# Differential attention: issue sequence of the row-tiled score matmuls in the PSUM score strip

A Trainium2 kernel in Tile, reviewed for correctness before it was run.

## The reference

~~~python
import math
import jax, jax.numpy as jnp
from jax import lax
import numpy as np
D_MODEL = 1024
BATCH = 1
SEQ = 1024
DEPTH = 2
CTX_LEN = 256
GRID_W = 64
N_MIXERS = 3
EPS = 1e-6
D_FF = 4 * D_MODEL
ATTN_HEADS = 8
ATTN_HD = D_MODEL // ATTN_HEADS // 2
ATTN_VD = 2 * ATTN_HD
QK_COLS = ATTN_HEADS * 2 * ATTN_HD
V_COLS = ATTN_HEADS * ATTN_VD
Q_BLOCK = 128
ROPE_BASE = 10000.0
S5_GROUP = 16
S5_GROUPS = D_MODEL // S5_GROUP
S5_STATE = 64
S5_CHUNK = 128
LRU_BW = 256
LRU_WIDTH = ((4 * D_MODEL // 3 + LRU_BW - 1) // LRU_BW) * LRU_BW
LRU_BLOCKS = LRU_WIDTH // LRU_BW
LRU_C = 8.0
CONV_W = 4
CONV_LEFT = 2
kernel_name = "hybrid_diffattn_s5_rglru_ctxprefix"
def rmsnorm(x, g):
    xf = x.astype(jnp.float32)
    y = xf * lax.rsqrt(jnp.mean(xf * xf, axis=-1, keepdims=True) + EPS)
    return (y * g.astype(jnp.float32)).astype(x.dtype)
def _linear_combine(left, right):
    a_l, b_l = left
    a_r, b_r = right
    return a_l * a_r, a_r * b_l + b_r
def axial_rope(row, col):
    n_freq = ATTN_HD // 4
    inv = ROPE_BASE ** (-jnp.arange(n_freq, dtype=jnp.float32) / n_freq)
    ang = jnp.concatenate([row[:, None].astype(jnp.float32) * inv,
                           col[:, None].astype(jnp.float32) * inv], axis=-1)
    return jnp.cos(ang), jnp.sin(ang)
def apply_rope(t, cos, sin):
    half = ATTN_HD // 2
    tf = t.astype(jnp.float32)
    t1, t2 = tf[..., :half], tf[..., half:]
    cs = cos[:, None, None, :]
    sn = sin[:, None, None, :]
    out = jnp.concatenate([t1 * cs - t2 * sn, t1 * sn + t2 * cs], axis=-1)
    return out.astype(t.dtype)
def diff_attention(h_lat, h_ctx, w_qkv, w_o, lam_vecs, subln_g, lambda_init, rope, need_ctx):
    bsz, seq, _ = h_lat.shape
    cos, sin = rope
    scale = ATTN_HD ** -0.5
    def heads_qk(t):
        return t.reshape(t.shape[0], t.shape[1], ATTN_HEADS, 2, ATTN_HD)
    def heads_v(t):
        return t.reshape(t.shape[0], t.shape[1], ATTN_HEADS, ATTN_VD)
    q_l, k_l, v_l = jnp.split(jnp.einsum('btd,de->bte', h_lat, w_qkv), [QK_COLS, 2 * QK_COLS], axis=-1)
    q_l = apply_rope(heads_qk(q_l), cos, sin) * scale
    k_l = apply_rope(heads_qk(k_l), cos, sin)
    k_c, v_c = jnp.split(jnp.einsum('btd,de->bte', h_ctx, w_qkv[:, QK_COLS:]), [QK_COLS], axis=-1)
    k_c, v_c = heads_qk(k_c), heads_v(v_c)
    k_all = jnp.concatenate([k_c, k_l], axis=1)
    v_all = jnp.concatenate([v_c, heads_v(v_l)], axis=1)
    lf = lam_vecs.astype(jnp.float32)
    lam = jnp.exp(jnp.sum(lf[0] * lf[1])) - jnp.exp(jnp.sum(lf[2] * lf[3])) + lambda_init
    def attend(q, k, v):
        s = jnp.einsum('bqhcd,bkhcd->bhcqk', q, k).astype(jnp.float32)
        p = jax.nn.softmax(s, axis=-1)
        w = p[:, :, 0] - lam * p[:, :, 1]
        o = jnp.einsum('bhqk,bkhe->bqhe', w.astype(v.dtype), v)
        return rmsnorm(o, subln_g) * (1.0 - lambda_init)
    n_blocks = seq // Q_BLOCK
    qb = jnp.moveaxis(q_l.reshape(bsz, n_blocks, Q_BLOCK, ATTN_HEADS, 2, ATTN_HD), 1, 0)
    o_l = lax.map(lambda qq: attend(qq, k_all, v_all), qb)
    o_l = jnp.moveaxis(o_l, 0, 1).reshape(bsz, seq, V_COLS)
    y_lat = jnp.einsum('bte,ed->btd', o_l, w_o)
    y_ctx = None
    if need_ctx:
        q_c = heads_qk(jnp.einsum('btd,de->bte', h_ctx, w_qkv[:, :QK_COLS])) * scale
        o_c = attend(q_c, k_c, v_c).reshape(bsz, h_ctx.shape[1], V_COLS)
        y_ctx = jnp.einsum('bte,ed->btd', o_c, w_o)
    return y_lat, y_ctx
def s5_discretize(a_re, a_im, b_re, b_im, log_dt):
    lam = lax.complex(a_re.astype(jnp.float32), a_im.astype(jnp.float32))
    dt = jnp.exp(log_dt.astype(jnp.float32))[:, None]
    lam_bar = jnp.exp(lam * dt)
    b_mat = lax.complex(b_re.astype(jnp.float32), b_im.astype(jnp.float32))
    b_bar = ((lam_bar - 1.0) / lam)[..., None] * b_mat
    return lam_bar, b_bar
def s5_scan(u, lam_bar, b_bar, c_mat, h0):
    bsz, t_len, _ = u.shape
    n_chunks = t_len // S5_CHUNK
    ug = u.astype(jnp.float32).reshape(bsz, n_chunks, S5_CHUNK, S5_GROUPS, S5_GROUP)
    ug = jnp.moveaxis(ug, 1, 0)
    a = jnp.broadcast_to(lam_bar, (bsz, S5_CHUNK, S5_GROUPS, S5_STATE))
    def step(h, uc):
        bu = jnp.einsum('gpc,btgc->btgp', b_bar, uc.astype(jnp.complex64))
        a_cum, hs = lax.associative_scan(_linear_combine, (a, bu), axis=1)
        hs = hs + a_cum * h[:, None]
        y = jnp.real(jnp.einsum('gcp,btgp->btgc', c_mat, hs))
        return hs[:, -1], y
    h_last, ys = lax.scan(step, h0, ug)
    return jnp.moveaxis(ys, 0, 1).reshape(bsz, t_len, D_MODEL), h_last
def s5_mixer(h_lat, h_ctx, a_re, a_im, b_re, b_im, c_re, c_im, log_dt, d_skip, w_glu, need_ctx):
    bsz = h_lat.shape[0]
    lam_f, b_f = s5_discretize(a_re[0], a_im[0], b_re[0], b_im[0], log_dt[0])
    lam_b, b_b = s5_discretize(a_re[1], a_im[1], b_re[1], b_im[1], log_dt[1])
    c_f = lax.complex(c_re[0].astype(jnp.float32), c_im[0].astype(jnp.float32))
    c_b = lax.complex(c_re[1].astype(jnp.float32), c_im[1].astype(jnp.float32))
    zeros = jnp.zeros((bsz, S5_GROUPS, S5_STATE), jnp.complex64)
    y_cf, h_cf = s5_scan(h_ctx, lam_f, b_f, c_f, zeros)
    y_cb, h_cb = s5_scan(h_ctx[:, ::-1], lam_b, b_b, c_b, zeros)
    y_lf, _ = s5_scan(h_lat, lam_f, b_f, c_f, h_cf)
    y_lb, _ = s5_scan(h_lat[:, ::-1], lam_b, b_b, c_b, h_cb)
    d32 = d_skip.astype(jnp.float32)
    def glu(y, h):
        g = jax.nn.gelu(y.astype(h.dtype))
        o1, o2 = jnp.split(jnp.einsum('btd,de->bte', g, w_glu), 2, axis=-1)
        return o1 * jax.nn.sigmoid(o2)
    y_lat = glu(y_lf + y_lb[:, ::-1] + d32 * h_lat.astype(jnp.float32), h_lat)
    y_ctx = glu(y_cf + y_cb[:, ::-1] + d32 * h_ctx.astype(jnp.float32), h_ctx) if need_ctx else None
    return y_lat, y_ctx
def depthwise_conv(u, w, b):
    out = lax.conv_general_dilated(u, w[:, None, :], window_strides=(1,),
                                   padding=[(CONV_LEFT, CONV_W - 1 - CONV_LEFT)],
                                   dimension_numbers=('NWC', 'WIO', 'NWC'),
                                   feature_group_count=u.shape[-1])
    return out + b
def rglru_mixer(h_lat, h_ctx, w_in, conv_w, conv_b, w_gate, b_gate, a_param, w_out, need_ctx):
    bsz = h_lat.shape[0]
    def branches(h):
        gate_in, rec_in = jnp.split(jnp.einsum('btd,de->bte', h, w_in), 2, axis=-1)
        return jax.nn.gelu(gate_in), depthwise_conv(rec_in, conv_w, conv_b)
    def gate_terms(u, d):
        t_len = u.shape[1]
        ub = u.reshape(bsz, t_len, LRU_BLOCKS, LRU_BW)
        g = jnp.einsum('btnh,knhe->kbtne', ub, w_gate[d]).reshape(2, bsz, t_len, LRU_WIDTH)
        g = g.astype(jnp.float32) + b_gate[d][:, None, None, :].astype(jnp.float32)
        r = jax.nn.sigmoid(g[0])
        ig = jax.nn.sigmoid(g[1])
        log_a = -LRU_C * r * jax.nn.softplus(-a_param[d].astype(jnp.float32))
        a = jnp.exp(log_a)
        b = jnp.sqrt(-jnp.expm1(2.0 * log_a)) * (ig * u.astype(jnp.float32))
        return a, b
    def run(ab, h0):
        a_cum, hs = lax.associative_scan(_linear_combine, ab, axis=1)
        return hs + a_cum * h0[:, None, :]
    g_c, u_c = branches(h_ctx)
    g_l, u_l = branches(h_lat)
    zeros = jnp.zeros((bsz, LRU_WIDTH), jnp.float32)
    hc_f = run(gate_terms(u_c, 0), zeros)
    hc_b = run(gate_terms(u_c[:, ::-1], 1), zeros)
    hl_f = run(gate_terms(u_l, 0), hc_f[:, -1])
    hl_b = run(gate_terms(u_l[:, ::-1], 1), hc_b[:, -1])
    y_lat = jnp.einsum('bte,ed->btd', (hl_f + hl_b[:, ::-1]).astype(g_l.dtype) * g_l, w_out)
    y_ctx = None
    if need_ctx:
        y_ctx = jnp.einsum('bte,ed->btd', (hc_f + hc_b[:, ::-1]).astype(g_c.dtype) * g_c, w_out)
    return y_lat, y_ctx
def sqrelu_mlp(h, w1, w2):
    return jnp.einsum('btf,fd->btd', jnp.square(jax.nn.relu(jnp.einsum('btd,df->btf', h, w1))), w2)
def setup_inputs(seed: int = 0) -> dict:
    key = jax.random.key(seed)
    ks = iter(jax.random.split(key, 40))
    f32 = jnp.float32
    def nrm(shape, scale):
        return jax.random.normal(next(ks), shape, f32) * scale
    n_a = len(range(0, DEPTH, N_MIXERS))
    n_b = len(range(1, DEPTH, N_MIXERS))
    n_c = len(range(2, DEPTH, N_MIXERS))
    x = nrm((BATCH, SEQ, D_MODEL), 1.0)
    c = nrm((BATCH, D_MODEL), 1.0)
    ctx = nrm((BATCH, CTX_LEN, D_MODEL), 1.0)
    c_ctx = nrm((D_MODEL,), 1.0)
    ada_w = nrm((DEPTH, D_MODEL, 6 * D_MODEL), 0.5 * D_MODEL ** -0.5)
    ada_b = nrm((DEPTH, 6 * D_MODEL), 0.01)
    norm_g = 1.0 + nrm((DEPTH, 4, D_MODEL), 0.01)
    mlp_w1 = nrm((DEPTH, D_MODEL, D_FF), D_MODEL ** -0.5)
    mlp_w2 = nrm((DEPTH, D_FF, D_MODEL), D_FF ** -0.5)
    attn_w_qkv = nrm((n_a, D_MODEL, 2 * QK_COLS + V_COLS), D_MODEL ** -0.5)
    attn_w_o = nrm((n_a, V_COLS, D_MODEL), V_COLS ** -0.5)
    attn_lambda = nrm((n_a, 4, ATTN_HD), 0.1)
    attn_subln = 1.0 + nrm((n_a, ATTN_VD), 0.01)
    s5_a_re = -0.5 + nrm((n_b, 2, S5_GROUPS, S5_STATE), 0.01)
    s5_a_im = jnp.pi * jnp.arange(S5_STATE, dtype=f32) * jnp.ones((n_b, 2, S5_GROUPS, 1), f32)
    s5_b_re = nrm((n_b, 2, S5_GROUPS, S5_STATE, S5_GROUP), (2 * S5_GROUP) ** -0.5)
    s5_b_im = nrm((n_b, 2, S5_GROUPS, S5_STATE, S5_GROUP), (2 * S5_GROUP) ** -0.5)
    s5_c_re = nrm((n_b, 2, S5_GROUPS, S5_GROUP, S5_STATE), S5_STATE ** -0.5)
    s5_c_im = nrm((n_b, 2, S5_GROUPS, S5_GROUP, S5_STATE), S5_STATE ** -0.5)
    s5_log_dt = jax.random.uniform(next(ks), (n_b, 2, S5_GROUPS), f32, math.log(1e-3), math.log(1e-1))
    s5_d = nrm((n_b, D_MODEL), 1.0)
    s5_w_glu = nrm((n_b, D_MODEL, 2 * D_MODEL), D_MODEL ** -0.5)
    lru_w_in = nrm((n_c, D_MODEL, 2 * LRU_WIDTH), D_MODEL ** -0.5)
    lru_conv_w = nrm((n_c, CONV_W, LRU_WIDTH), CONV_W ** -0.5)
    lru_conv_b = nrm((n_c, LRU_WIDTH), 0.01)
    lru_w_gate = nrm((n_c, 2, 2, LRU_BLOCKS, LRU_BW, LRU_BW), LRU_BW ** -0.5)
    lru_b_gate = nrm((n_c, 2, 2, LRU_WIDTH), 0.01)
    a0 = jax.random.uniform(next(ks), (n_c, 2, LRU_WIDTH), f32, 0.9, 0.999)
    s = a0 ** (1.0 / LRU_C)
    lru_a_param = jnp.log(s) - jnp.log1p(-s)
    lru_w_out = nrm((n_c, LRU_WIDTH, D_MODEL), LRU_WIDTH ** -0.5)
    return {"x": x, "c": c, "ctx": ctx, "c_ctx": c_ctx,
            "ada_w": ada_w, "ada_b": ada_b, "norm_g": norm_g, "mlp_w1": mlp_w1, "mlp_w2": mlp_w2,
            "attn_w_qkv": attn_w_qkv, "attn_w_o": attn_w_o, "attn_lambda": attn_lambda, "attn_subln": attn_subln,
            "s5_a_re": s5_a_re, "s5_a_im": s5_a_im, "s5_b_re": s5_b_re, "s5_b_im": s5_b_im,
            "s5_c_re": s5_c_re, "s5_c_im": s5_c_im, "s5_log_dt": s5_log_dt, "s5_d": s5_d, "s5_w_glu": s5_w_glu,
            "lru_w_in": lru_w_in, "lru_conv_w": lru_conv_w, "lru_conv_b": lru_conv_b, "lru_w_gate": lru_w_gate,
            "lru_b_gate": lru_b_gate, "lru_a_param": lru_a_param, "lru_w_out": lru_w_out}
def reference(x, c, ctx, c_ctx, ada_w, ada_b, norm_g, mlp_w1, mlp_w2,
              attn_w_qkv, attn_w_o, attn_lambda, attn_subln,
              s5_a_re, s5_a_im, s5_b_re, s5_b_im, s5_c_re, s5_c_im, s5_log_dt, s5_d, s5_w_glu,
              lru_w_in, lru_conv_w, lru_conv_b, lru_w_gate, lru_b_gate, lru_a_param, lru_w_out):
    seq = x.shape[1]
    rows = seq // GRID_W
    row = jnp.repeat(jnp.arange(rows), GRID_W)
    col = jnp.tile(jnp.arange(GRID_W), rows)
    rope = axial_rope(row, col)
    xc = ctx
    sc = jax.nn.silu(c)
    scc = jax.nn.silu(c_ctx)
    for i in range(DEPTH):
        need_ctx = i < DEPTH - 1
        mod_l = (jnp.einsum('bd,de->be', sc, ada_w[i]) + ada_b[i])[:, None, :]
        mod_c = jnp.einsum('d,de->e', scc, ada_w[i]) + ada_b[i]
        sh1, s1, g1, sh2, s2, g2 = jnp.split(mod_l, 6, axis=-1)
        csh1, cs1, cg1, csh2, cs2, cg2 = jnp.split(mod_c, 6, axis=-1)
        h_lat = rmsnorm(x, norm_g[i, 0]) * (1.0 + s1) + sh1
        h_ctx = rmsnorm(xc, norm_g[i, 0]) * (1.0 + cs1) + csh1
        kind, j = i % N_MIXERS, i // N_MIXERS
        if kind == 0:
            lambda_init = 0.8 - 0.6 * math.exp(-0.3 * i)
            y_lat, y_ctx = diff_attention(h_lat, h_ctx, attn_w_qkv[j], attn_w_o[j], attn_lambda[j],
                                          attn_subln[j], lambda_init, rope, need_ctx)
        elif kind == 1:
            y_lat, y_ctx = s5_mixer(h_lat, h_ctx, s5_a_re[j], s5_a_im[j], s5_b_re[j], s5_b_im[j],
                                    s5_c_re[j], s5_c_im[j], s5_log_dt[j], s5_d[j], s5_w_glu[j], need_ctx)
        else:
            y_lat, y_ctx = rglru_mixer(h_lat, h_ctx, lru_w_in[j], lru_conv_w[j], lru_conv_b[j], lru_w_gate[j],
                                       lru_b_gate[j], lru_a_param[j], lru_w_out[j], need_ctx)
        x = x + g1 * rmsnorm(y_lat, norm_g[i, 1])
        h = rmsnorm(x, norm_g[i, 2]) * (1.0 + s2) + sh2
        x = x + g2 * rmsnorm(sqrelu_mlp(h, mlp_w1[i], mlp_w2[i]), norm_g[i, 3])
        if need_ctx:
            xc = xc + cg1 * rmsnorm(y_ctx, norm_g[i, 1])
            hc = rmsnorm(xc, norm_g[i, 2]) * (1.0 + cs2) + csh2
            xc = xc + cg2 * rmsnorm(sqrelu_mlp(hc, mlp_w1[i], mlp_w2[i]), norm_g[i, 3])
    return x
_drawn_inputs = setup_inputs
def setup_inputs(seed=0):
    import zlib
    import numpy as np
    out = dict(_drawn_inputs(seed))
    spreads = {}
    factors = {'norm_g': 7.039, 'attn_lambda': 3.057, 'attn_subln': 8.0, 's5_a_re': 8.0}
    for name, (base, spread) in spreads.items():
        noise = np.random.default_rng([zlib.crc32(name.encode()), seed]).standard_normal(out[name].shape)
        drawn = base * np.exp(spread * noise) if base else spread * noise
        out[name] = __import__('jax').numpy.asarray(drawn.astype(out[name].dtype))
    for name, factor in factors.items():
        out[name] = (out[name] * factor).astype(out[name].dtype)
    return out
~~~

## The kernel before

This version passed the check below.

Parts that the change does not touch are left out, as marked.

~~~python
import numpy as np
import concourse.bass as bass
import concourse.tile as tile
from concourse import mybir
F32 = mybir.dt.float32
F32R = mybir.dt.float32r
I32 = mybir.dt.int32
AF = mybir.ActivationFunctionType
ALU = mybir.AluOpType
AX = mybir.AxisListType
KB = 256
EPS = 1e-6
TILE_KW = {"schedule_with_timeline_sim": True}
def rope_tables():
    inv = np.float32(10000.0) ** (-np.arange(16, dtype=np.float32) / np.float32(16))
    tok = np.arange(1024)
    ang = np.concatenate(
        [(tok // 64).astype(np.float32)[:, None] * inv, (tok % 64).astype(np.float32)[:, None] * inv], 1
    )
    cos, sin = np.cos(ang).astype(np.float32), np.sin(ang).astype(np.float32)
    order = tok.reshape(4, 32, 4, 2).transpose(0, 3, 2, 1).reshape(-1)
    cos, sin = cos[order].T, sin[order].T
    return np.concatenate([cos] * 4, 0), np.concatenate([-sin, sin, -sin, sin], 0)
TWO_PI = 2.0 * np.pi
PI_IN = float(np.float32(3.1415925))
CW = [6.28125, float(np.float32(TWO_PI - 6.28125)), float(TWO_PI - 6.28125 - float(np.float32(TWO_PI - 6.28125)))]
LN2 = [0.693359375, float(np.log(2.0) - 0.693359375)]
MAGIC = 12582912.0
PHASE = float(np.float32(2.0**32 / TWO_PI))
UNPHASE = float(np.nextafter(np.float32(TWO_PI / 2.0**32), np.float32(0)))
CONSTS = {
    "dmask": np.tile(np.eye(16, dtype=np.float32), (8, 1)),
# ... lines 33 to 42 left out
def bcast(ap, axis, n):
    dims = [list(d) for d in ap.ap]
    dims.insert(axis, [0, n])
    return bass.AP(ap.tensor, ap.offset, dims)
class Ring:
    def __init__(self, items):
# ... lines 49 to 52 left out
class Prog:
# ... lines 54 to 74 left out
    def step(self, n=1):
        while n and self.bg:
# ... lines 77 to 79 left out
            except StopIteration:
                self.bg.pop(0)
    def drain(self):
        while self.bg:
            self.step()
# ... lines 85 to 97 left out
    def mm3(self, out, ah, al, bh, bl, first, last, **kw):
        mm = self.nc.tensor.matmul
        mm(out, ah, bh, start=first, stop=False, **kw)
        mm(out, ah, bl, start=False, stop=False, **kw)
# ... lines 102 to 115 left out
    def setup(self):
        nc, I = self.nc, self.I
        c = self.cst
        self.ident = c.tile([128, 128], F32, name="ident")
        self.dma(self.ident, I["ident"])
        stat = c.tile([128, 16, 4], F32, name="stat")
        self.stat = Ring([stat[:, i, :] for i in range(16)])
        self.mhalf = c.tile([128, 10], F32, name="mhalf")
        nc.gpsimd.memset(self.mhalf, -0.5)
        rows, rows2, rows3 = self.fv(0, 128), self.fv(0.5, 128)[0:96], self.fv(1, 128)[0:64]
        self.modc = c.tile([128, 2, 6, 2, 8], F32, name="modc")
        self.ng = c.tile([128, 2, 4, 8], F32, name="ng")
        self.scT = scT = c.tile([128, 48], F32, name="scT")
        self.adat = c.tile([128, 256], F32, name="adat")
        self.r8 = c.tile([128, 128], F32, name="r8")
        tl = c.tile([128, 4, 10], F32, name="tl")
# ... lines 132 to 136 left out
        b = self.misc.next()
        nc.tensor.transpose(b[:, 0:16], rows[0:16, :], self.ident[0:16, 0:16])
        nc.scalar.activation(
            scT[:, 0:16].rearrange("p (k m) -> p m k", m=2),
# ... lines 141 to 143 left out
        b = self.misc.next()
        nc.tensor.transpose(b[:, 0:96], rows2, self.ident[0:96, 0:96])
        for m in range(2):
            nc.vector.tensor_copy(self.modc[:, :, :, m].rearrange("p l s k -> p (l s) k"),
                                  b[:, 0:96].rearrange("p (s k) -> p s k", k=8))
        self.dma(rows3, I["norm_g"].rearrange("l s (k p) -> (l s k) p", p=128))
        b = self.misc.next()
        nc.tensor.transpose(b[:, 0:64], rows3, self.ident[0:64, 0:64])
        nc.vector.tensor_copy(self.ng.rearrange("p l s k -> p (l s k)"), b[:, 0:64])
    def ada(self, l, seg, acc):
# ... lines 154 to 156 left out
    def ada_product(self, w, k, acc):
        for j in range(4):
            self.nc.tensor.matmul(
                acc[32 * j : 32 * j + 32, 0:256], self.scT[:, 2 * k : 2 * k + 32], w[:, 256 * j : 256 * j + 256],
                start=k == 0, stop=k == 7)
# ... lines 162 to 172 left out
    def ada_cols(self, l, seg, acc):
        nc, t = self.nc, self.adat
        for h in range(2):
            nc.tensor.transpose(acc[:, 128 * h : 128 * h + 128], t[:, 128 * h : 128 * h + 128], self.ident)
        m = self.modc[:, l, seg]
        mv = m.rearrange("p m (j h) -> p m j h", h=2)
# ... lines 179 to 192 left out
    def ada_half_products(self, ws, l, seg, half, acc, t=None):
        nc = self.nc
        for k in range(8):
            for j in range(4):
                nc.tensor.matmul(acc[32 * j : 32 * j + 32], self.scT[:, 2 * k : 2 * k + 32],
                                 ws[k // 2][:, k % 2, 128 * j : 128 * j + 128], start=k == 0, stop=k == 7)
        if t is None:
            t = self.adat[:, 0:128]
            nc.scalar.activation(t, acc, AF.Copy)
        else:
            nc.vector.tensor_copy(t, acc)
        nc.tensor.transpose(acc, t, self.ident)
        m = self.modc[:, l, seg, :, 4 * half : 4 * half + 4]
        nc.vector.tensor_tensor(m, acc.rearrange("p (j r) -> p r j", j=4)[:, 0:2], m, ALU.add)
# ... lines 207 to 211 left out
    def rows_out(self, l, acc):
        nc = self.nc
        nc.tensor.transpose(acc[0:96, 0:128], self.modc[:, l].rearrange("p s m k -> p (s m k)"), self.ident)
        t = self.adat[0:96, 0:128]
        nc.vector.tensor_copy(t, acc[0:96, 0:128])
# ... lines 217 to 237 left out
    G_TOK = (512, 512, 256)
    G_TILES = ((0, 1, 2, 3), (4, 5, 6, 7), (8, 9))
# ... lines 240 to 243 left out
    def to_feature(self, tiles, A, B, hi, lo, banks, tmps, k, eng=None, act=False):
# ... lines 245 to 247 left out
        for i, t in enumerate(tiles):
            nc.tensor.transpose(b[:, 128 * i : 128 * i + 128], t[:, 128 * k : 128 * k + 128], self.ident)
        t = tmps.next()[:, 0:n]
        if act:
# ... lines 252 to 256 left out
    PAIRS = ((0, 1), (2, 3), (4,))
    def v_norm(self, g):
        tiles = []
        xs = [self.xs.next() for _ in self.PAIRS[g]]
        for pr, x in zip(self.PAIRS[g], xs):
            self.pair_dma((self.I["x"][0], self.I["ctx"][0]), pr, x)
        for x in xs:
            for sl in range(2):
                r = self.rms(x[:, sl], self.f0(4.5, 1024))
                self.nc.gpsimd.tensor_scalar(x[:, sl], x[:, sl], r, 1.0, ALU.mult, ALU.mult)
                tiles.append(x[:, sl])
        return tiles
    def phase_v(self):
        nc, I = self.nc, self.I
        self.xs = Ring([self.f0(8.5 + 8 * i, 2, 1024) for i in range(4)] + [self.fv(0, 2, 1024)])
        tmps = [Ring([v(o, 512), v(o + 2, 512)]) for v, o in ((self.fv, 0), (self.wv, 12), (self.wv, 12))]
        self.hT = self.hgroups()
        A, B = self.modc[:, 0, 1], self.modc[:, 0, 0]
        banks = [Ring([self.bank(i) for i in b]) for b in ((4, 6), (4, 6, 7), (4, 6, 7))]
        proj = Ring([self.bank(i) for i in range(4)])
        wr = [(self.rv(51 - 8 * i, 2, 512), self.rv(55 - 8 * i, 2, 512)) for i in range(4)]
        wt = [(hi[:, j], lo[:, j]) for hi, lo in wr for j in range(2)]
        wq = I["attn_w_qkv"][0].rearrange("(k p) n -> p k n", p=128)
        stg = Ring([self.rv(x, 2, 512) for x in (19, 23)])
        def load(ring, nb, order=range(4)):
            raws = [ring.next() for _ in order]
            for kk, raw in zip(order, raws):
                self.dma(shaped(raw, (2, 512)), wq[:, 2 * kk : 2 * kk + 2, 2048 + 512 * nb : 2560 + 512 * nb])
            return raws
        def weights(raws, order, engs):
            for raw, kk, eng in zip(raws, order, engs):
                hi, lo = wr[kk]
                self.split(hi, lo, shaped(raw, (2, 512)), eng)
        def feature(g, k, eng=None):
            m = 1 if g == 2 else 0
            self.to_feature(tiles[g], A[:, m], B[:, m], self.hT[g][0], self.hT[g][1], banks[g], tmps[g], k, eng, k % 2 == 1)
        def product(b, g, i, k, ks=range(8)):
            hh, hl = (t[:, k, 128 * i : 128 * i + 128] for t in self.hT[g])
            self.mm3(b, hh, hl, wt[k][0], wt[k][1], k == ks[0], k == ks[-1])
        def out(b, nb, g, i):
            kt = (2 + 4 * g + i) if g < 2 else i
            s = stg.next()
            nc.scalar.activation(s[:, 0], b, AF.Copy)
            nc.vector.tensor_tensor(s[:, 1], b, s[:, 0].bitcast(F32), ALU.subtract)
            for h in range(2):
                self.dma(self.Vd[4 * nb : 4 * nb + 4, h, :, kt].rearrange("h p e -> p h e"),
                         s[:, h].bitcast(F32).rearrange("p (h e) -> p h e", h=4))
        tiles = [self.v_norm(0)]
        acc = self.bank(5)
        for half in range(2):
            for seg in (1, 0):
                self.ada_half(0, seg, half, self.bank(5 if seg else 7))
            kk = range(2 * half, 2 * half + 2)
            weights(load(self.raw, 0, kk), kk, [nc.vector if half else nc.gpsimd] * 2)
        self.raw = Ring([self.wv(4 * i, 1024) for i in range(3)])
        self.bg = [self.interleave([self.ada(0, seg, acc) for seg in (2, 3, 4)] + [self.rows_out(0, acc)],
                                   [self.s5_prep()])]
        bs = [proj.next() for _ in range(4)]
        for k in range(8):
            feature(0, k, nc.vector)
            for i in range(4):
                product(bs[i], 0, i, k)
        tiles.append(self.v_norm(1))
        for i in range(4):
            out(bs[i], 0, 0, i)
        for k in range(8):
            feature(1, k)
            self.step()
        tiles.append(self.v_norm(2))
        raws = load(Ring([self.f0(32.5, 1024), self.f0(36.5, 1024)]), 1, (3, 2))
        tok = [(g, i) for g in range(3) for i in range(len(self.G_TILES[g]))]
        for nb in range(2):
            for n, (g, i) in enumerate(tok[4 * (1 - nb) :]):
                if nb == 0 and n < 2:
                    for k in range(4 * n, 4 * n + 4):
                        feature(2, k)
                b = proj.next()
                ks = range(7, -1, -1) if (nb, n) in ((0, 5), (1, 0)) else range(8)
                for k in ks:
                    product(b, g, i, k, ks)
                if nb == 0 and n == 1:
                    raws += load(Ring([self.fv(0, 1024), self.fv(4, 1024)]), 1, (1, 0))
                elif nb == 0 and n == 5:
                    weights(raws, range(3, -1, -1), [None] * 4)
                out(b, nb, g, i)
                if nb and n == 1:
                    queries = self.b_start()
                if nb and n:
                    next(queries, None)
                self.step(6 if nb and n else 7)
        self.drain()
        for _ in queries:
            pass
    def proj_weights(self, h, T):
        wq = self.I["attn_w_qkv"][0].rearrange("(k p) n -> p k n", p=128)
        raw = shaped(self.raw.next(), (8, 128))
        self.dma(raw, wq[:, :, 1024 * T + 128 * h : 1024 * T + 128 * h + 128])
        wt = []
        def split(half):
            hi, lo = self.wr.next()
            self.split(hi, lo, raw[:, 4 * half : 4 * half + 4], self.nc.gpsimd)
            wt.extend((hi[:, j], lo[:, j]) for j in range(4))
            return wt
        return split
    def proj_group(self, h, T, g, wt):
        nc = self.nc
        n, c0 = self.G_TOK[g], (256, 768, 0)[g]
        b = self.qb.next()[:, 0:n]
        scale = 1.0 if T else -0.125
        t = slice(c0 - 256, c0 + 256)
        hT = self.hT[g]
        q, sw, qc, s = self.rq, self.rs, self.rc, self.stg[:, :, 0:n]
        def product(k):
            return lambda: self.mm3(b, wt[k][0], wt[k][1], hT[0][:, k], hT[1][:, k], k == 0, k == 7)
        def out():
            dst = self.Kd if T else self.Qd
            self.dma(dst[h % 2, :, :, c0 : c0 + n].rearrange("l p n -> p l n"), s.bitcast(F32))
        def direct():
            nc.scalar.activation(s[:, 0], b, AF.Copy, scale=scale)
            nc.vector.scalar_tensor_tensor(s[:, 1], b, scale, s[:, 0].bitcast(F32), ALU.mult, ALU.subtract)
            out()
        def evac():
            nc.scalar.activation(q, b, AF.Copy, scale=scale)
            nc.vector.scalar_tensor_tensor(qc, b, scale, self.cosT[:, t], ALU.mult, ALU.mult)
            for j in range(4):
                self.dma(sw[32 * j : 32 * j + 32], q[32 * (j ^ 1) : 32 * (j ^ 1) + 32])
        def sine():
            nc.gpsimd.tensor_tensor(sw, sw, self.sinT[:, t], ALU.mult)
        def add():
            nc.vector.tensor_tensor(qc, qc, sw, ALU.add)
        def store():
            self.split(s[:, 0], s[:, 1], qc)
            out()
        return [product(k) for k in range(8)], [direct] if g == 2 else [evac, None, sine, add, store]
    def lam_setup(self):
        nc, I = self.nc, self.I
        t, pr = self.fv(0, 256), self.fv(1, 2, 64)
        self.dma(t, I["attn_lambda"].rearrange("o a b -> o (a b)").to_broadcast((128, 256)))
        t4 = shaped(t, (2, 2, 64))
        nc.vector.tensor_tensor(pr, t4[:, :, 0], t4[:, :, 1], ALU.mult)
        st = self.lamc = self.cst.tile([128, 12], F32, name="lamc")
        nc.vector.tensor_reduce(st[:, 0:2], pr, AX.X, ALU.add)
        nc.scalar.activation(st[:, 2:4], st[:, 0:2], AF.Exp)
        nc.scalar.activation(st[:, 4:6], st[:, 2:4], AF.Ln)
        nc.vector.tensor_tensor(st[:, 4:6], st[:, 0:2], st[:, 4:6], ALU.subtract)
        nc.vector.tensor_scalar(st[:, 4:6], st[:, 4:6], 1.0, None, ALU.add)
        nc.vector.tensor_tensor(st[:, 2:4], st[:, 2:4], st[:, 4:6], ALU.mult)
        nc.vector.tensor_tensor(st[:, 6:7], st[:, 3:4], st[:, 2:3], ALU.subtract)
        nc.vector.tensor_scalar(st[:, 6:7], st[:, 6:7], -0.2, None, ALU.add)
        self.neglam = st[:, 6:7]
        self.dma(st[:, 7:8], I["attn_subln"].rearrange("o e -> e o"))
        nc.vector.tensor_scalar(st[:, 7:8], st[:, 7:8], 0.8, None, ALU.mult)
        self.sg = st[:, 7:8]
        self.ones = st[:, 8:9]
        nc.vector.memset(self.ones, 1.0)
    TERMS = ((0, 0), (0, 1), (1, 0))
    def scores(self, u, Q, K):
        mm = self.nc.tensor.matmul
        def tiles(qs, *parts):
            for n, (i, j) in enumerate(self.TERMS):
                for c, k0, k1, o in parts:
                    rows = slice(64 * c, 64 * c + 64)
                    mm(self.PS[:, o : o + k1 - k0], Q[rows, i, qs], K[j][rows, k0:k1], start=n == 0, stop=n == 2)
        if u == 0:
            for t in range(2):
                tiles(slice(128 * t, 128 * t + 128), (0, 0, 256, 512 * t), (1, 0, 256, 1024 + 512 * t))
            return
        qs = slice(128 * ((u - 1) % 2), 128 * ((u - 1) % 2) + 128)
        part = lambda c, k0, k1: (c, k0, k1, 1280 * c + k0)
        tiles(qs, part(0, 1024, 1280), part(1, 256, 512))
        self.nc.tensor.drain()
        tiles(qs, part(0, 0, 512), part(1, 768, 1280))
        tiles(qs, part(0, 512, 1024), part(1, 512, 768), part(1, 0, 256))
    def maxima(self, u, p, sm):
        ts = self.nc.vector.tensor_scalar
        if u == 0:
            for t in range(2):
                for c in range(2):
                    i = 512 * t + 1024 * c
                    ts(p[c][:, 256 * t : 256 * t + 256], self.PS[:, i : i + 256], 1.0, None, ALU.mult, ALU.min,
                       accum_out=sm[:, 2 * t + c : 2 * t + c + 1])
        else:
            for c in range(2):
                ts(p[c], self.PS[:, 1280 * c : 1280 * c + 1280], 1.0, None, ALU.mult, ALU.min, accum_out=sm[:, c : c + 1])
    def exps(self, u, c, p, sm, s0, sn):
        nc = self.nc
        if u == 0:
            for t in range(2):
                x = p[c][:, 256 * t : 256 * t + 256]
                nc.scalar.activation(x, x, AF.Exp, bias=sm[:, 2 * t + c : 2 * t + c + 1], scale=-1.0,
                                     accum_out=(sn if c else s0)[:, t : t + 1])
        else:
            nc.scalar.activation(p[c], p[c], AF.Exp, bias=sm[:, c : c + 1], scale=-1.0,
                                 accum_out=sn[:, 0:1] if c else s0[:, u + 1 : u + 2])
    def combine(self, u, p, s0, sn):
        v = self.nc.vector
        for t in range(2 if u == 0 else 1):
            q = t if u == 0 else u + 1
            v.reciprocal(sn[:, 2:3], sn[:, t : t + 1])
            v.scalar_tensor_tensor(sn[:, 3:4], s0[:, q : q + 1], sn[:, 2:3], self.neglam, ALU.mult, ALU.mult)
            k = slice(256 * t, 256 * t + 256) if u == 0 else slice(0, 1280)
            v.scalar_tensor_tensor(p[0][:, k], p[1][:, k], sn[:, 3:4], p[0][:, k], ALU.mult, ALU.add)
    def w_part(self, u, w, n, tb):
        if u == 0:
            for kt in range(2):
                for t in range(2):
                    self.nc.tensor.transpose(tb[:, 256 * kt + 128 * t : 256 * kt + 128 * t + 128],
                                             w[:, 256 * t + 128 * kt : 256 * t + 128 * kt + 128], self.ident)
            return shaped(tb, (2, 256)), self.wT[0][:, 0:2], self.wT[1][:, 0:2]
        k0, k1 = ((0, 4), (4, 6), (6, 10))[n]
        for kt in range(k0, k1):
            self.nc.tensor.transpose(tb[:, 128 * (kt - k0) : 128 * (kt - k0) + 128],
                                     w[:, 128 * kt : 128 * kt + 128], self.ident)
        qs = slice(128 * ((u - 1) % 2), 128 * ((u - 1) % 2) + 128)
        return shaped(tb[:, 0 : 128 * (k1 - k0)], (k1 - k0, 128)), self.wT[0][:, k0:k1, qs], self.wT[1][:, k0:k1, qs]
    def w_evac(self, tb, hi, lo, direct):
        nc = self.nc
        if direct:
            nc.scalar.activation(hi, tb, AF.Copy)
            nc.vector.tensor_tensor(lo, tb, hi.bitcast(F32), ALU.subtract)
        else:
            m, n = tb.shape[1:]
            t = shaped(self.wraw.next()[:, 0 : m * n], (m, n))
            nc.scalar.activation(t, tb, AF.Copy)
            nc.gpsimd.tensor_scalar(hi, t, 1.0, 0.0, ALU.mult, ALU.add)
            nc.gpsimd.tensor_tensor(lo, t, hi.bitcast(F32), ALU.subtract)
    def manual(self):
        nc = self.nc
        return self.tc.manual_schedule(engines={nc.tensor.engine, nc.vector.engine, nc.scalar.engine, nc.gpsimd.engine})
    AHEAD = {0: ((1, 2), (1, 0)), 2: ((1, 1),), 3: ((0, 2),), 5: ((0, 0),), 7: ((0, 1),)}
    def b_start(self):
        self.rq, self.rs, self.rc = self.fv(0, 512), self.fv(2, 512), self.fv(4, 512)
        self.cosT, self.sinT = self.wv(8, 1024), self.wv(12, 1024)
        self.raw = Ring([self.wv(0, 1024), self.wv(4, 1024)])
        self.wr = Ring([(self.rv(4 * i, 4, 128), self.rv(4 * i + 2, 4, 128)) for i in range(3)])
        self.stg = self.rv(12, 2, 512)
        self.qb = Ring([self.bank(i) for i in (4, 5)])
        splits = [self.proj_weights(0, 1), self.proj_weights(0, 0)]
        self.dma(self.cosT, self.I["cos_t"])
        self.dma(self.sinT, self.I["sin_t"])
        post = []
        for split, T in zip(splits, (1, 0)):
            split(0)
            wt = split(1)
            for g in (2, 0, 1):
                products, rest = self.proj_group(0, T, g, wt)
                for f in products:
                    f()
                for f in post:
                    f()
                rest[0]()
                post = rest[2:]
                yield
        for f in post:
            f()
    def phase_b(self):
        nc, mm = self.nc, self.nc.tensor.matmul
        p0 = Ring([self.view(self.F1, 5 * i, (1280,)) for i in range(2)])
        p1 = self.view(self.F1, 10, (1280,))
        self.wraw = Ring([self.view(self.F1, 15 + 2 * i, (512,)) for i in range(3)])
        o = self.fv(6, 256)
        sq = self.adat
        self.raw = Ring([self.wv(0, 1024)])
        Kr = Ring([self.view(self.R1, 5 * i, (1280,)) for i in range(3)])
        Vr = Ring([self.rv(36 + 5 * i, 10, 128) for i in range(3)] + [self.view(self.R1, 15, (10, 128))])
        Qr = Ring([self.rv(51 + 2 * i, 2, 256) for i in range(2)])
        self.wT = self.rv(16, 10, 256), self.rv(26, 10, 256)
        pb = self.bank(6)
        loaded = {}
        def load_k(h, c):
            K = loaded[h, "k", c] = self.rv(0, 1280) if (h, c) == (7, 1) else Kr.next()
            for k0, k1 in ((0, 256), (256, 1280)):
                self.dma(K[:, k0:k1].bitcast(F32), self.Kd[h % 2, c, :, k0:k1])
        def load_v(h):
            V = loaded[h, "v"] = Vr.next(), Vr.next()
            for j in range(2):
                self.dma(V[j].bitcast(F32), self.Vd[h, j])
        def load_q(h, pair):
            Q = Qr.next()
            cols = slice(256 * pair, 256 * pair + 256)
            self.dma(Q.bitcast(F32), self.Qd[h % 2, :, :, cols].rearrange("l p n -> p l n"))
            loaded[h, pair] = Q
        def values(h, pair):
            V = loaded[h, "v"]
            last = 2 if pair == 0 else 10
            for kt in range(last):
                self.mm3(pb[:, 0:256], V[0][:, kt], V[1][:, kt], self.wT[0][:, kt], self.wT[1][:, kt],
                         kt == 0, kt == last - 1)
        hst = self.fv(7, 3, 8, 10)
        def pair_out(h, pair):
            d = o7[pair % 2] if h == 7 else o
            nc.scalar.activation(d, pb[:, 0:256], AF.Copy)
            nc.gpsimd.tensor_tensor(sq, d, d, ALU.mult)
            if h < 7:
                self.dma(self.od[h, :, 256 * pair : 256 * pair + 256], d)
        def pair_sums(h, pair):
            for i in range(2):
                mm(pb[:, 256 + i : 257 + i], sq[:, 128 * i : 128 * i + 128], self.ones, start=True, stop=True)
            nc.scalar.activation(hst[:, 1, h, 2 * pair : 2 * pair + 2], pb[:, 256:258], AF.Copy)
        def norm_calc(h, q0=0, q1=10):
            tmp, v, rs = (hst[:, j, h, q0:q1] for j in range(3))
            nc.vector.tensor_tensor(tmp, tmp, tmp, ALU.mult)
            nc.vector.tensor_scalar(tmp, tmp, EPS, None, ALU.mult)
            nc.vector.scalar_tensor_tensor(v, v, 1.0 / 128, tmp, ALU.mult, ALU.add)
            return lambda: self.rsqrt(rs, v)
        nob, nrb = self.wv(4, 256), self.wv(5, 256)
        nhi, nlo = self.wv(6, 256).bitcast(F32R), self.wv(7, 256).bitcast(F32R)
        def norm_rows(h):
            nc.tensor.transpose(pb[0:10, 384:512], hst[:, 2, h], self.ident)
            rT = nrb[0:10, 0:128]
            nc.scalar.activation(rT, pb[0:10, 384:512], AF.Copy)
            self.dma(self.rsd[h], rT)
        def norm_load(h, pair):
            self.dma(nob, self.od[h, :, 256 * pair : 256 * pair + 256])
            self.dma(nrb, self.rsd[h, 2 * pair : 2 * pair + 2].rearrange("a b -> (a b)").partition_broadcast(128))
        def norm_pair(h, pair):
            nc.vector.scalar_tensor_tensor(nob, nob, self.sg, nrb, ALU.mult, ALU.mult)
            self.split(nhi, nlo, nob, nc.gpsimd)
            for j, t in enumerate((nhi, nlo)):
                self.dma(self.on[h, j, :, 256 * pair : 256 * pair + 256], t.bitcast(F32))
        cols7 = ((2, 0), (0, 0), (0, 256), (1, 0), (1, 256))
        buf6 = [(nob, nrb), (self.wv(6, 256), self.wv(7, 256))]
        pairs6 = {6: (0, 1), 7: (2, 3), 8: (4,)}
        def load6(u):
            for (ob, rb), pair in zip(buf6, pairs6[u]):
                self.dma(ob, self.od[6, :, 256 * pair : 256 * pair + 256])
                self.dma(rb, self.rsd[6, 2 * pair : 2 * pair + 2].rearrange("a b -> (a b)").partition_broadcast(128))
        def norm6(u):
            for (ob, rb), pair in zip(buf6, pairs6[u]):
                g, c0 = cols7[pair]
                nc.vector.scalar_tensor_tensor(ob, ob, self.sg, rb, ALU.mult, ALU.mult)
                self.split(self.oT[g][0][:, 6, c0 : c0 + 256], self.oT[g][1][:, 6, c0 : c0 + 256], ob, nc.gpsimd)
        o7 = [self.fv(1 + i, 256) for i in range(2)]
        diag, ones = self.fv(3, 2, 128), self.fv(0, 128)
        def norm7(pair):
            b = pb[:, 256:512]
            newton = norm_calc(7, 2 * pair, 2 * pair + 2)
            g, c0 = cols7[pair]
            def diagonals():
                newton()
                for i in range(2):
# ... lines 598 to 658 left out
        with self.manual():
            for n in range(72 + 5):
# ... lines 661 to 670 left out
                if front:
                    K = loaded[h, 'k', 0], loaded[h, 'k', 1]
                    pair = (u + 1) // 2
                    Q = loaded[h, pair]
# ... lines 675 to 797 left out
    def s5_prep(self):
# ... lines 799 to 860 left out
        for j in range(2):
            nc.tensor.transpose(b[:, 128 * j : 128 * j + 128], dup[:, j].rearrange("p a b -> p (a b)"), self.ident)
        v.tensor_copy(self.r8, b[:, 0:128])
        ts(pc, b[:, 128:256], PHASE, None, ALU.mult)
        self.dma(self.phd, pc)
        yield
        def to_cols(rows, T, c0, n):
            for i in range(0, n, 4):
                b = self.misc.next()
                m = min(4, n - i)
                for j in range(m):
                    nc.tensor.transpose(b[:, 128 * j : 128 * j + 128],
                                        rows[:, i + j].rearrange("p a b -> p (a b)"), self.ident)
                nc.scalar.activation(T[:, :, c0 + i : c0 + i + m], b[:, 0 : 128 * m].rearrange("p (c x) -> p x c", c=m),
# ... lines 875 to 918 left out
        T = fv(23.5, 128, 34)
# ... lines 920 to 931 left out
        for j, p in enumerate((pr, pi)):
            w = T[:, :, 9 * j : 9 * j + 9].rearrange("p (d g) i -> p d g i", d=2)
            x = T[:, :, 18 + 8 * j : 26 + 8 * j].rearrange("p (d g) i -> p d g i", d=2)
            for i0 in (0, 4, 8):
                b = self.misc.next()
                for i in range(i0, min(i0 + 4, 9)):
                    nc.tensor.transpose(b[:, 128 * (i - i0) : 128 * (i - i0) + 128], p[:, i].rearrange("p a b -> p (a b)"),
                                        self.ident)
                for i in range(i0, min(i0 + 4, 9)):
# ... lines 941 to 951 left out
    def s5_tables(self, o, w, acc, acc2):
# ... lines 953 to 981 left out
        def products(i):
            tb_, W, XT, Xs, q = ins[i % 3][2], Wr[i % 2], XTr[i % 2], Xr[i % 2], todo[i]
            d, x0 = q // 16, 4 * q
            for j in range(4):
                nc.tensor.transpose(acc[:, 128 * j : 128 * j + 128], XT[:, j].rearrange("p s c -> p (s c)"), self.ident)
            nc.scalar.activation(Xs.rearrange("p x n -> p (x n)"), acc, AF.Copy)
            X = shaped(self.recd[q % 16][:, 768 * d : 768 * d + 768], (4, 192))
            self.dma(X[:, :, 0:128], Xs)
            self.dma(X[:, :, 128:192], Xs[:, :, 0:64])
            for j in range(4):
                nc.tensor.matmul(acc2[32 * j : 32 * j + 32, 0:128], tb_[:, j],
                                 W[:, j, d : d + 8].rearrange("p i c -> p (i c)"), start=True, stop=True)
            nc.scalar.activation(Ks[:, q % 2], acc2[:, 0:128], AF.Copy)
# ... lines 995 to 1027 left out
    def s5_phases(self, o):
# ... lines 1029 to 1046 left out
        A = self.fv(o, 128, 10).bitcast(I32)
# ... lines 1048 to 1055 left out
    def phase_c(self):
# ... lines 1057 to 1059 left out
        G = [self.fv(44, 1024), self.fv(48, 1024)]
# ... lines 1061 to 1063 left out
        A, B = self.modc[:, 0, 4], self.modc[:, 0, 3]
# ... lines 1065 to 1124 left out
    PRODUCTS = (("A11", "B11", "P"), ("S1", "T1", "R"), ("S2", "T2", "P"), ("S4", "B22", "R"), ("S3", "T3", "P"),
# ... lines 1126 to 1142 left out
    def blocks(self):
        B = {}
# ... lines 1145 to 1229 left out
    HEAD = 6
    def hid_out(self, f, g, t):
        self.dma(self.hidd[g][f], t)
    def mlp0_head(self):
        B = self.B = self.blocks()
# ... lines 1235 to 1250 left out
    def mlp0_up(self):
# ... lines 1252 to 1259 left out
        for p in range(self.HEAD // 2, 16):
# ... lines 1261 to 1271 left out
            self.pair_products(w, B, mb, tmps[p % 2].items, emit)
        self.drain()
    def mlp0_start(self):
        h = lambda off, n: self.hv(off, n)
# ... lines 1276 to 1307 left out
    def mlp0_down(self):
        for q in range(6):
            self.load_w2(q + 1)
            for g in (2, 0, 1):
                self.mlp0_group(q, g, lambda i: self.step(2 - i % 2))
                self.load_hid(q + 1, g)
        self.drain()
        self.load_w2(7)
        self.load_hid(7, 0)
# ... lines 1317 to 1357 left out
    def m0_tile(self, i):
        nc = self.nc
        v, pool = nc.vector, nc.gpsimd
        G, A, B = self.m0rows
# ... lines 1362 to 1392 left out
    def s5(self):
        nc = self.nc
        v, act, pool, mm = nc.vector, nc.scalar, nc.gpsimd, nc.tensor.matmul
        U = self.u_view()
        ggs = [self.view(self.U, 48, (8, 8, 16)), self.fv(38, 8, 8, 16)]
# ... lines 1398 to 1434 left out
        def inputs(n, d):
            X = slots[n % 2][0] if n else shaped(x_first, (2, 4, 192))
# ... lines 1437 to 1442 left out
        def rotate(n, d):
            (Ps, Pc), (t1, t2) = phs[(2 * n + d) % 3], ts[d][n % 2]
            for j, (t, P) in enumerate(((t1, Pc), (t2, Ps))):
                b = xbank(n, d, j)
                x = bass.AP(b.tensor, b.offset + (159 if d else 0),
                            [list(b.ap[0]), [512, 2], [160, 2], [-1 if d else 1, 160]])
                four = lambda a: a.rearrange("p (a b) n -> p a b n", b=2)
# ... lines 1450 to 1456 left out
        def back(eng, n, d, j):
            Ps, Pc = phs[(2 * n + d) % 3]
            o = cs[d][n % 2][j]
            if d:
                o = bass.AP(o.tensor, o.offset + 127, [list(o.ap[0]), [128, 4], [-1, 128]])
            h = slice(31, 159)
            eng.tensor_tensor(o, ts[d][n % 2][1][:, :, h], (Ps if j else Pc)[:, :, h], ALU.mult)
# ... lines 1464 to 1471 left out
        def tr(kb, g, b):
            for i in range(4):
                nc.tensor.transpose(b[:, 128 * i : 128 * i + 128], ggs[kb % 2][:, 4 * g + i].rearrange("p g c -> p (g c)"), self.ident)
        def tr_out(kb, g, b):
            hi, lo = gT[g][0][:, kb], gT[g][1][:, kb]
# ... lines 1477 to 1561 left out
    def glu(self):
# ... lines 1563 to 1565 left out
        G = self.fv(32, 1024)
# ... lines 1567 to 1600 left out
    def glu_done(self, g, y1, G, xs, tmps, tb):
        nc = self.nc
        A, B = self.modc[:, 1, 4, 0], self.modc[:, 1, 3, 0]
# ... lines 1604 to 1625 left out
    RUNS = ((0, True), (1, True), (0, False), (1, False), (0, False), (1, True), (0, False))
    def mlp1_up(self):
# ... lines 1628 to 1636 left out
        B = self.blocks()
# ... lines 1638 to 1723 left out
    def mlp1_down(self):
# ... lines 1725 to 1727 left out
        C = [self.view(self.F5, 4 * i, (1024,)) for i in range(8)]
# ... lines 1729 to 1792 left out
    def run(self):
        tc = self.tc
        pool = lambda name, **kw: tc.tile_pool(name=name, bufs=1, **kw)
        with pool("cst") as self.cst, pool("psp", space=bass.MemoryType.PSUM) as psp, \
             pool("drp", space=bass.MemoryType.DRAM) as drp, pool("hp") as hp:
            dt = lambda name, *shape: drp.tile(list(shape), F32, name=name)
            self.PS = psp.tile([128, 4096], F32, name="PS")
# ... lines 1800 to 1809 left out
            self.phd, self.ptd = dt("phd", 128, 128), drp.tile([128, 13 * KB], I32, name="ptd")
# ... lines 1811 to 1813 left out
            self.H = hp.tile([128, 80 * KB], F32R, name="H")
            self.W = hp.tile([128, 16 * KB], F32, name="W")
            self.raw = Ring([self.wv(4 * i, 1024) for i in range(4)])
            self.misc = Ring([self.bank(i) for i in range(6, 8)])
            with pool("r0") as rp, pool("fc") as cp:
                self.R, self.F = rp.tile([128, 59 * KB], F32R, name="R0"), cp.tile([128, 8 * KB], F32, name="FC")
                with pool("f0") as fp:
                    self.F0 = fp.tile([128, 41 * KB], F32, name="F0")
# ... lines 1822 to 1826 left out
                with pool("r1") as rp, pool("f1") as fp:
                    self.R1, self.F1 = rp.tile([128, 20 * KB], F32R, name="R1"), fp.tile([128, 21 * KB], F32, name="F1")
# ... lines 1829 to 1834 left out
            with pool("rt") as rp:
                self.R = rp.tile([128, 64 * KB], F32R, name="RT")
                with pool("f2") as fp:
                    self.F = fp.tile([128, 56 * KB], F32, name="F2")
# ... lines 1839 to 1844 left out
                with pool("r3") as rp, pool("fu") as fp:
                    self.R3, self.FU = rp.tile([128, 28 * KB], F32R, name="R3"), fp.tile([128, 30 * KB], F32, name="FU")
                    self.mlp0_up()
            with pool("fd") as fp:
                self.F = fp.tile([128, 56 * KB], F32, name="FD")
                with pool("rd") as rp:
                    self.RD = rp.tile([128, 64 * KB], F32R, name="RD")
                    self.mlp0_start()
                    self.mlp0_down()
                with pool("u") as up:
                    self.U = up.tile([128, 62 * KB], F32, name="U")
# ... lines 1856 to 1862 left out
            with pool("r4") as rp, pool("f4") as fp:
                self.R, self.F = rp.tile([128, 76 * KB], F32R, name="R4"), fp.tile([128, 46 * KB], F32, name="F4")
# ... lines 1865 to 1869 left out
            with pool("k1") as k1, pool("k3") as k3, pool("f5") as fp, pool("r5") as rp:
                self.K1, self.K3 = k1.tile([128, 32 * KB], F32, name="K1"), k3.tile([128, 32 * KB], F32, name="K3")
                self.F5, self.R5 = fp.tile([128, 32 * KB], F32, name="F5"), rp.tile([128, 20 * KB], F32R, name="R5")
# ... lines 1873 to 1885 left out
INS = ["x", "c", "ctx", "c_ctx", "ada_w", "ada_b", "norm_g", "mlp_w1", "mlp_w2", "attn_w_qkv", "attn_w_o",
       "attn_lambda", "attn_subln", "s5_a_re", "s5_a_im", "s5_b_re", "s5_b_im", "s5_c_re", "s5_c_im",
       "s5_log_dt", "s5_d", "s5_w_glu"]
def kernel(**inputs):
# ... lines 1890 to 1893 left out
    for name, a in [(n, inputs[n]) for n in INS] + list(CONSTS.items()):
        a = np.ascontiguousarray(a)
        arrays["in_" + name] = a
        aps[name] = nc.dram_tensor("in_" + name, a.shape, mybir.dt.from_np(a.dtype), kind="ExternalInput").ap()
    out = nc.dram_tensor("out_x", (1, 1024, 1024), F32, kind="ExternalOutput").ap()
# ... lines 1899 to 1903 left out
~~~

## The change

The attention phase computes both score maps of a head with 64-row matmuls, so that the two components sit in different row tiles of the PE array and run side by side. For a latent query block, three groups of float32r products fill 2560 contiguous PSUM columns, 1280 per component. The change lets the three groups issue back to back without emptying the PE pipeline after the first one. This shortens the tensor engine's path in a phase that runs once per head and query block.

~~~diff
--- before.py
+++ after.py
@@ -423,9 +423,8 @@
             return
         qs = slice(128 * ((u - 1) % 2), 128 * ((u - 1) % 2) + 128)
         part = lambda c, k0, k1: (c, k0, k1, 1280 * c + k0)
         tiles(qs, part(0, 1024, 1280), part(1, 256, 512))
-        self.nc.tensor.drain()
         tiles(qs, part(0, 0, 512), part(1, 768, 1280))
         tiles(qs, part(0, 512, 1024), part(1, 512, 768), part(1, 0, 256))
     def maxima(self, u, p, sm):
         ts = self.nc.vector.tensor_scalar
~~~

## The check

The check is the build for the chip, then a run in the instruction-level simulator with its race detector on. The run must end, and the outputs must be finite and agree with the reference within bounds. The ways it can end:

A. it passes
B. a data race: two accesses to the same memory (SBUF, PSUM or DRAM) that nothing orders, a PSUM bank conflict among them
C. a semaphore race: a wait that different increments can meet, or an increment or clear that is not ordered with a wait and can change what the wait sees
D. deadlock or hang: instructions wait on each other for ever, whether the build finds the cycle, the simulator stops, or the run times out
E. NaN or inf turns up in an output or on the way
F. wrong values: finite, but they differ from the reference by more than the check allows
G. a read of memory that was never written or still holds another tile's data, or an access out of bounds
H. the build refuses the kernel: no space, an operand or instruction that the hardware rules do not allow, or a check of the builder such as low-precision accumulation
I. the chip stops the program with an error

## The review, before the run

The only edit removes `self.nc.tensor.drain()` from `scores`. Operands, shapes and flags are unchanged, so the question is what the drain ordered.

**Bank map.** `PS` is `[128, 4096]` fp32, so a bank is 512 columns. `part` places component c at `1280 * c + k0`.
- Group 1: c=0 keys 1024:1280 go to columns 1024:1280, bank 2. c=1 keys 256:512 go to 1536:1792, bank 3.
- Group 2: c=0 goes to 0:512, bank 0. c=1 goes to 2048:2560, bank 4.
- Group 3: c=0 goes to 512:1024, bank 1. c=1 goes to 1792:2048, bank 3, and to 1280:1536, bank 2.

1280 is not a multiple of 512, so the components share bank 2. Row tile 0 writes its lower half in group 1 and row tile 64 writes its upper half in group 3. Bank 3 is written twice, but only by c=1. Banks 0, 1 and 4 have one writer each.

**What orders the two bank 2 writers.** `rows = slice(64 * c, 64 * c + 64)` puts them in different row tiles, which the array may run concurrently. The Trainium skill's PSUM page says that different row tiles may not access one bank at the same time and that software must ensure this. All 128 output partitions are written, so every quadrant is shared.

Both writers are on TensorE. They have no consumer between them, so no semaphore wait arises there. The drain stood after the last c=0 write to bank 2 and before the first c=1 write to it. After the change only issue order separates them.

**The argument for safety.** Between the pair lie six 512-column matmuls of group 2 and the start of group 3. Matmuls start and complete in program order, and c=0 work serialises within its row tile. On silicon an actual overlap is unlikely. A detector that treats row tiles as independent streams, joined only by a drain or a semaphore, would still report the pair. The original placement suggests the drain served this purpose: the `u == 0` branch has no drain, and there c=0 uses banks 0 and 1 while c=1 uses banks 2 and 3.

**Checked and found safe.**
- Accumulation: each group starts with `start=n == 0`. The group 3 starts in banks 2 and 3 clear bits only after the earlier sums there have issued their last term, and clearing leaves data alone.
- Across units: `maxima` reads all 2560 columns before the next `scores` overwrites them. The vector read waits for the matmuls and the next matmuls wait for the read, so bank 2 is ordered between units.
- From `u == 0` to `u == 1`: c=1 wrote 1024:1280 and c=0 writes it next, again with `maxima` between.
- Consumers: `maxima`, `exps` and `combine` cover the same ranges as before, and every column is still written.
- Operand buffers: `Q` and `K` are only read here, and their reloads remain ordered with the matmuls.
- Scheduling: the tensor engine is in `manual()`, so the groups keep their code order.
- Deadlock, space and legality: a removed drain adds no wait, tile or new instruction form.
- Numerics: the same products in the same order.

**Least trusted place.** The pair in bank 2 deserves the least trust: `part(0, 1024, 1280)` in the first group against `part(1, 0, 256)` in the third. Nothing left in the code synchronises the two row tiles. The doubt is whether the detector accepts in-order issue on one engine as ordering.

Chances: A 27%, B 67%, C 1%, D 1%, E 0.5%, F 1.5%, G 0.5%, H 1%, I 0.5%.

Forecast: B

## The result

The version failed with a data race.

~~~text
PsumBankConflict: PSUM bank conflict (core 0): PE WRITE(PS_66) and the earlier PE WRITE(PS_66) both use PSUM bank 2, partitions 0-31, and nothing orders them: the earlier instruction is PE instruction #1091 and engine PE is only synchronized with PE instructions through #1062. PSUM collision: two Tensor Engine matmuls from different row tiles (stationary operands at SBUF partitions 0 and 64, tiling mode 64x128) write the same PSUM bank quadrant (partitions 0-127 and 0-127) without ordering. The PE array runs different row tiles of one tiling mode concurrently; on trn2 this is NRT error 1004 (PSUM_COLLISION) at 4 or more fp32 columns per matmul and silently wrong sums at 1-2 columns. Order the two with a semaphore wait, or put them on different banks. (neuron-cc's scheduler fences such pairs, in a pass concourse does not run; Tile serializes the accesses to each PSUM bank.)
Prior Instruction I-1918 :  PE Matmult out=[dt.float32@PS_66_set+1024:[[4096, 128], [1, 256]]] in=[dt.float32r@R1_1811_set+1024:[[5120, 64], [1, 256]], dt.float32r@R0_105_set+13824:[[15104, 64], [1, 128]]] start_tensor_calc=False stop_tensor_calc=True tile_size=(64, 128) tile_position=(0, 0) 
Current Instruction I-1928 :  PE Matmult out=[dt.float32@PS_66_set+1280:[[4096, 128], [1, 256]]] in=[dt.float32r@R1_1811_set+327680:[[5120, 64], [1, 256]], dt.float32r@R0_105_set+980224:[[15104, 64], [1, 128]]] start_tensor_calc=True stop_tensor_calc=False tile_size=(64, 128) tile_position=(64, 0) 
~~~

## The repair

A later version passed the same check. Against the failing version:

~~~diff
--- before.py
+++ after.py
@@ -401,35 +401,36 @@
         nc.vector.tensor_tensor(st[:, 4:6], st[:, 0:2], st[:, 4:6], ALU.subtract)
         nc.vector.tensor_scalar(st[:, 4:6], st[:, 4:6], 1.0, None, ALU.add)
         nc.vector.tensor_tensor(st[:, 2:4], st[:, 2:4], st[:, 4:6], ALU.mult)
         nc.vector.tensor_tensor(st[:, 6:7], st[:, 3:4], st[:, 2:3], ALU.subtract)
         nc.vector.tensor_scalar(st[:, 6:7], st[:, 6:7], -0.2, None, ALU.add)
         self.neglam = st[:, 6:7]
         self.dma(st[:, 7:8], I["attn_subln"].rearrange("o e -> e o"))
         nc.vector.tensor_scalar(st[:, 7:8], st[:, 7:8], 0.8, None, ALU.mult)
         self.sg = st[:, 7:8]
-        self.ones = st[:, 8:9]
+        self.ones, self.seen = st[:, 8:9], st[:, 10:11]
         nc.vector.memset(self.ones, 1.0)
     TERMS = ((0, 0), (0, 1), (1, 0))
     def scores(self, u, Q, K):
         mm = self.nc.tensor.matmul
         def tiles(qs, *parts):
             for n, (i, j) in enumerate(self.TERMS):
                 for c, k0, k1, o in parts:
                     rows = slice(64 * c, 64 * c + 64)
                     mm(self.PS[:, o : o + k1 - k0], Q[rows, i, qs], K[j][rows, k0:k1], start=n == 0, stop=n == 2)
         if u == 0:
             for t in range(2):
                 tiles(slice(128 * t, 128 * t + 128), (0, 0, 256, 512 * t), (1, 0, 256, 1024 + 512 * t))
             return
         qs = slice(128 * ((u - 1) % 2), 128 * ((u - 1) % 2) + 128)
         part = lambda c, k0, k1: (c, k0, k1, 1280 * c + k0)
         tiles(qs, part(0, 1024, 1280), part(1, 256, 512))
+        self.nc.scalar.activation(self.seen, self.PS[:, 1024:1025], AF.Copy)
         tiles(qs, part(0, 0, 512), part(1, 768, 1280))
         tiles(qs, part(0, 512, 1024), part(1, 512, 768), part(1, 0, 256))
     def maxima(self, u, p, sm):
         ts = self.nc.vector.tensor_scalar
         if u == 0:
             for t in range(2):
                 for c in range(2):
                     i = 512 * t + 1024 * c
                     ts(p[c][:, 256 * t : 256 * t + 256], self.PS[:, i : i + 256], 1.0, None, ALU.mult, ALU.min,
~~~

## Which parts matter

Each of these was run through the same check:

- only the part of the repair at lines 410 to 410 (from `self.ones = st[:, 8:9]`) of the failing version: failed with a data race, as before

## Why

The fault lies in the missing order between two row tiles that share a PSUM bank. `part` places component c at column `1280 * c + k0`, and a bank holds 512 fp32 columns. Because 1280 is not a multiple of 512, bank 2 (columns 1024 to 1535) holds the end of component 0 and the start of component 1.

`part(0, 1024, 1280)` writes columns 1024:1280 in the first group. `part(1, 0, 256)` writes columns 1280:1536 in the third. The first uses operand partitions 0 to 63 and the second 64 to 127, so they are different row tiles.

The printed instructions match these two parts.
- I-1918 writes at `+1024` with `tile_position=(0, 0)` and `stop_tensor_calc=True`. It is term n = 2 of the first group.
- I-1928 writes at `+1280` with `tile_position=(64, 0)` and `start_tensor_calc=True`. It is term n = 0 of the third group. Its key offset 327680 is 64 × 5120, that is partition 64, column 0.
- Both take the same query slice. 980224 − 64 × 15104 = 13568 is its high part, and 13824 = 13568 + 256 is its low part.
- Numbering the 21 matmuls of a latent call in code order, these are the 5th and the 15th. The distance of ten agrees with the instruction numbers.

With the drain, PE was ordered with the first group before the later groups began. Without it, nothing between the 5th and 15th matmul makes PE wait for its own earlier work. The checker therefore finds PE synchronised only through #1062, while the earlier writer is #1091. The columns are disjoint, but the rule goes by bank and quadrant.

The line of the repair that works is `self.nc.scalar.activation(self.seen, self.PS[:, 1024:1025], AF.Copy)`. ScalarE must wait for the first group's write before it reads column 1024. The third group's write to bank 2 must then wait for that read, because Tile serialises accesses of two engines to one bank of a tile, disjoint columns included. The chain PE, ScalarE, PE is a real completion wait between the two row tiles, so it cures the fault rather than only silencing the check. The second group writes banks 0 and 4, so this read need not hold it back.

The new `self.seen` on line 410 only names column 10 of `lamc` as the copy's destination. Nothing printed reads it. Run alone, it failed with the data race as before. The activation was not run without it; it would then have no destination by that name.

The evidence does not settle which wait #1062 belongs to, or why Tile gave the two PE writes no wait of their own. The likely reason is that both are TensorE instructions, for which Tile gives queue order only.

## On a chip

The Trainium skill's PSUM page states that writes from different row tiles into one bank and quadrant raise error 1004 at four or more fp32 columns per matmul, and these have 256. Whether this pair would overlap in time is not shown: nine matmuls stand between them, including seven 512-column ones, four of them in row tile 0 itself, and the skill's TensorE page says matmuls start and complete in program order. Harm on a chip is therefore possible by the rule but unlikely for this spacing, and it was not run.

## The review in hindsight

The review was right, and for the right reason. The deciding step was the bank arithmetic: "1280 is not a multiple of 512, so the components share bank 2." It then named the exact pair, `part(0, 1024, 1280)` against `part(1, 0, 256)`, which the tool reported at offsets 1024 and 1280.

It also saw that the pair had "no consumer between them, so no semaphore wait arises there". The repair supplies just such a consumer. The comparison with the `u == 0` branch, where the components keep to separate banks and no drain is needed, supported the reading of what the drain ordered.

Its remaining doubt was whether the checker takes in-order issue on one engine as ordering. The result answers that it does not, for different row tiles. No real flaw stands out in the review.

## What to carry to other kernels

When matmuls use fewer than 128 contraction rows at different start partitions, list for every PSUM bank which row tiles write it; disjoint columns do not make a shared bank safe. Program order on the tensor engine does not count for the checker as order between different row tiles of one tiling mode that write the same PSUM bank quadrant. Before removing a drain on the tensor engine, find the writes from different row tiles of one tiling mode to one bank quadrant that it separated, and make sure that a semaphore wait, such as one through a reader of that bank on another engine, or another drain still stands between them, or put them on different banks. A component stride that is not a whole number of banks is one place where such sharing can arise.
